# A change to a kernel

A Trainium2 kernel in raw Bass. Each change is traced through the code before it is run; then its result is given, and at the end why.

## The inputs

From the reference program:

~~~python
D_MODEL = 2048
BATCH = 1
SEQ = 256
DEPTH = 2
EXPAND = 2
D_INNER = EXPAND * D_MODEL
CONV_K = 4
EPS = 1e-6
LRU_WIDTH = D_INNER // 2
LRU_BLOCKS = 16
LRU_BLOCK = LRU_WIDTH // LRU_BLOCKS
LRU_C = 8.0
MLSTM_WIDTH = D_INNER - LRU_WIDTH
MLSTM_HEADS = 4
MLSTM_DV = MLSTM_WIDTH // MLSTM_HEADS
MLSTM_DQK = MLSTM_DV // 2
MLSTM_CHUNK = 64
MLSTM_GATE_IN = MLSTM_HEADS * (2 * MLSTM_DQK + MLSTM_DV)
EVEN_IN = LRU_WIDTH + MLSTM_WIDTH + D_INNER
SSD_HEADDIM = 64
SSD_HEADS = D_INNER // SSD_HEADDIM
SSD_GROUPS = 8
SSD_HPG = SSD_HEADS // SSD_GROUPS
SSD_STATE = 128
SSD_CHUNK = 128
SSD_CONV_DIM = D_INNER + 2 * SSD_GROUPS * SSD_STATE
SSD_IN = D_INNER + SSD_CONV_DIM + SSD_HEADS
N_EVEN = (DEPTH + 1) // 2
N_ODD = DEPTH // 2
DEPTH_2 = 1
D_SSM = 1024
SSM_GROUP = 16
N_SSM_GROUPS = D_SSM // SSM_GROUP
SSM_STATE = 64
SSM_DT_MIN = 1e-3
SSM_DT_MAX = 1e-1
GLA_HEADS = 4
GLA_DK = 128
GLA_DV = 256
GLA_GATE_RANK = 16
GLA_GATE_NORM = 16.0
GLA_CHUNK = 32
DIFF_HEADS = 4
def setup_inputs(seed=0):
    out = dict(first_inputs(seed))
    for name, value in second_inputs(seed + 1).items():
        if name != "x":
            out[name + "_2"] = value
    return out
def setup_inputs(seed=0):
    import zlib
    import numpy as np
    out = dict(_drawn_inputs(seed))
    spreads = {}
    factors = {'e_lru_ba': 8.0, 'e_lru_bx': 6.327, 'diff_lam_q1_2': 3.238}
    for name, (base, spread) in spreads.items():
        noise = np.random.default_rng([zlib.crc32(name.encode()), seed]).standard_normal(out[name].shape)
        drawn = base * np.exp(spread * noise) if base else spread * noise
        out[name] = __import__('jax').numpy.asarray(drawn.astype(out[name].dtype))
    for name, factor in factors.items():
        out[name] = (out[name] * factor).astype(out[name].dtype)
    return out
~~~

## The kernel

This version passes the check below. Parts that the changes do not touch are left out, as marked.

~~~python
from collections import namedtuple
from contextlib import ExitStack
import numpy as np
from concourse import mybir
F32 = mybir.dt.float32
F32R = mybir.dt.float32r
ACT = mybir.ActivationFunctionType
ALU = mybir.AluOpType
AX = mybir.AxisListType.X
MUL, ADD, SUB, MAX, MIN = ALU.mult, ALU.add, ALU.subtract, ALU.max, ALU.min
UB = 8
# ... lines 12 to 17 stand in the diff
    ("lru_lam", 16), ("conv_m_w", 64), ("conv_m_b", 16), ("b_if", 1), ("m_norm", 16),
    ("o_norm", 16), ("o_conv_w", 192), ("o_conv_b", 48), ("dt_bias", 1), ("a_log", 1),
    ("d_skip", 32), ("gnorm", 32), ("final_norm", 16), ("norm_mix", 16), ("a_re", 32),
    ("a_im", 32), ("log_dt", 32), ("ssm_d", 8), ("gla_b", 4), ("gla_norm", 2),
# ... lines 22 to 30 left out
SHP = [("ident", 128), ("ones", 128), ("mask", 384), ("gmask", 128), ("creset", 256), ("cmask", 8)]
# ... lines 32 to 37 left out
Tile = namedtuple("Tile", "kind args w c width x form")
Part = namedtuple("Part", "tile ks first last")
Go = namedtuple("Go", "chain args")
End = namedtuple("End", "chain args")
# ... lines 42 to 48 stand in the diff
}
def tile(kind, args, w, c, x="xn", width=128, form="f"):
    return Tile(kind, args, w, c, width, x, form)
def whole(t, kt):
    return Part(t, list(range(kt)), True, True)
def plan():
# ... lines 55 to 57 left out
    for k in range(16):
        if k < 15:
            p.append(Now("norm0", (k + 1,)))
        if k == 15:
            p.append(Now("consts", ()))
            p.append(Now("nend", (0,)))
# ... lines 64 to 107 left out
            p.append(whole(tile("xv", (g, s), "o_w_in", cols_[s]), 16))
# ... lines 109 to 115 left out
            p.append(whole(tile("zs", (g, j), "o_w_in", 512 * g + 128 * j), 16))
# ... lines 117 to 159 left out
        p.append(whole(tile("db", (n,), "diff_w_br_2", 128 * n, "dos"), 8))
# ... lines 161 to 237 left out
class Lane:
    def __init__(self, e, sem, marks):
        self.e, self.sem, self.n, self.marks, self.met = e, sem, 0, marks, {}
    def one(self, *names):
        self.n += 1
        for name in names:
            self.marks[name] = (self.sem, self.n)
        return self.sem, 1
    def note(self, name):
        self.marks[name] = (self.sem, self.n)
    @property
    def last(self):
        return self.sem, self.n
    def wait_ge(self, sem, n):
        if self.met.get(sem.name, 0) < n:
            self.met[sem.name] = n
            self.e.wait_ge(sem, n)
class Dry:
    def _none(self, *args, **kwargs):
# ... lines 257 to 259 left out
class Map:
    def __init__(self, nc, base, end):
        self.nc, self.at, self.end = nc, base, end
    def __call__(self, name, cols, dt=F32, rows=128):
        t = self.nc.alloc_sbuf_tensor_at(name, [rows, cols], dt, offset=self.at)
        self.at += (cols * 4 + 31) // 32 * 32
        assert self.at <= self.end, (name, self.at, self.end)
        return t[:, :]
def v3(ap, a):
# ... lines 269 to 275 stand in the diff
        end = nc.sbuf_usable_end
        fx = Map(nc, base, end)
        RAW = v3(fx("RAW", NRAW * UB * 128), NRAW)
        WH = v3(fx("WH", NW * UB * 128, F32R), NW)
        WL = v3(fx("WL", NW * UB * 128, F32R), NW)
        XN = v3(fx("XN", 16 * 512, F32R), 16)
        CV = fx("CV", NVEC)
        CS = fx("CS", NSHP)
        RSB = fx("RSB", 256)
        SQF = fx("SQ", 1024)
# ... lines 286 to 293 stand in the diff
        YS1 = v3(m("YS1", 32 * 512, F32R), 32)
        OZ = v3(m("OZ", 16 * 256), 16)
        w1 = m.at
# ... lines 297 to 310 left out
        ROWS = [m(f"ROW{i}", 256, rows=4) for i in range(6)]
        ONER = m("ONER", 256, rows=4)
        top_at = (end - 2304) // 32 * 32
        m = Map(nc, top_at, end)
        RC = m("RC", 512, rows=4)
# ... lines 316 to 318 left out
        ZBb = [v3(m(f"ZB{i}", 512), 2) for i in range(2)]
# ... lines 320 to 333 left out
        SPT = [m(f"SPt{i}", 16) for i in range(3)]
        m = Map(nc, XT, end)
        TMP = v3(m("TMP", 512), 2)
# ... lines 337 to 353 stand in the diff
        XP = v3(m("XP", 6 * 259), 6)
        RT = [XV1[0:64, i, :] for i in range(4)]
        ONE64 = XV1[0:64, 4, :]
# ... lines 357 to 366 left out
        DBI = m("DBI", 1024)
# ... lines 368 to 387 left out
        GQ = [m(f"GQ{i}", 256) for i in range(2)]
        GK = [m(f"GK{i}", 256) for i in range(2)]
# ... lines 390 to 397 left out
        ALR = m("ALR", 256, rows=16)
        WG = m("WG", 512, rows=16)
# ... lines 400 to 415 left out
        PS = [ctx.enter_context(nc.psum_tensor(f"ps{i}", [128, 512], F32))[:, :] for i in range(8)]
        def sem(name):
            return ctx.enter_context(nc.semaphore(name))
# ... lines 419 to 425 stand in the diff
        marks = {n: (s, 16) for n, s in dma_in.items()}
        where = {}
        counted = []
        def at(*name):
            return marks[name if name in marks else name[0]] if counted else (sp_none, 0)
        def bank(*user):
            return PS[where[user]] if counted else PS[0]
        def cv(name, c, n=1, rows=slice(0, 128)):
            return CV[rows, VOFF[name] + c:VOFF[name] + c + n]
        def cs(name, n=None, c=0, rows=slice(0, 128)):
            w = dict(SHP)[name]
            return CS[rows, SOFF[name] + c:SOFF[name] + c + (n or w)]
        ident, ones = cs("ident"), cs("ones")
        LAYER = {"e_w_in": 0, "o_w_in": 1, "w_in_2": 2, "ffn_w_up_2": 3}
        def tensor(e):
            pe = Lane(e, pe_done, marks)
            rings = {"main": [0, 1, 2, 3], "side": [4, 5, 6, 7], "y": []}
            turn = {"main": 0, "side": 0, "y": 0}
# ... lines 444 to 446 left out
            def take(ring, *user):
                ids = rings[ring]
                while ids[turn[ring] % len(ids)] in kept:
                    turn[ring] += 1
                b = ids[turn[ring] % len(ids)]
                turn[ring] += 1
                if b in holder:
                    pe.wait_ge(*at("free", *holder[b]))
                holder[b] = user
                where[user] = b
                return PS[b]
            def mm(dst, l, r, start=True, stop=True):
                return pe.e.matmul(dst, l, r, start=start, stop=stop, skip_group_check=True)
            def moving(t, k):
# ... lines 461 to 463 left out
                if t.x == "xc":
                    pe.wait_ge(*at("xc", t.args[0]))
                    return XCS[t.args[0] % 2][:, k, :]
                if t.x == "xm":
                    pe.wait_ge(*at("xmr", t.args[0]))
                    return XMS[t.args[0] % 2][:, k, :]
                if t.x == "lru":
                    pe.wait_ge(*at("xll", t.args[0]))
# ... lines 472 to 493 left out
            def block(t, k, start, stop):
                id_ = (t.kind,) + t.args
                if start:
                    open_[id_] = [take("main", *id_)]
                    if t.form == "t":
                        open_[id_].append(take("main", *id_, "b"))
# ... lines 500 to 514 left out
                        mm(banks[s], xh, h, start, False)
                        mm(banks[s], xh, l, False, False)
                        i = mm(banks[s], xl, h, False, stop)
                    blk[0] += 4
# ... lines 519 to 526 stand in the diff
                if L == 2:
                    pe.wait_ge(*at("sq1", L, 15))
                    mm(take("side", "nsum1", L)[:, 0:256], ones, RS1).then_inc(*pe.one(("nsum1", L)))
            def gate(kt, src):
                if gates_n[0] == 0:
                    take("side", "gates")
                    kept.add(holder_of("gates"))
                    pe.wait_ge(*at("wif"))
                i = mm(PS[holder_of("gates")][0:36, 0:256], WIF[:, kt, :], src, gates_n[0] == 0, gates_n[0] == 31)
# ... lines 536 to 543 left out
            def k_(h, j, s):
# ... lines 545 to 547 left out
            def v(h, j, s):
# ... lines 549 to 552 left out
                if gates_n[0] == 32:
                    i.then_inc(*pe.one(("gates",)))
                b = take("side", "vt", h, j)
                pe.e.transpose(b[:, 0:128], VF[:, j, 0:128], ident)
                pe.e.transpose(b[:, 128:256], VF[:, j, 128:256], ident).then_inc(*pe.one(("vt", h, j)))
            def gates(s):
                if s == 1:
                    kept.discard(holder_of("gates"))
                if s == 3:
# ... lines 562 to 564 left out
                    mm(b[:, 4:8], ROWS[2][:, 128:256], ident[0:4, 0:4]).then_inc(*pe.one(("gt",)))
            def heads(s):
                h, s = divmod(s, 12)
                Q, K, VT = QKV[h]
                if s == 0:
                    b0 = take("side", "at0", h)
                    pe.wait_ge(*at("rc"))
                    mm(b0, ident[0:4, h:h + 1].to_broadcast([4, 128]), RC).then_inc(*pe.one(("at0", h)))
                    b1 = take("side", "at1", h)
# ... lines 574 to 577 left out
                    mm(b1[:, 256:384], K[:, 1, 128:256], Q[:, 1, 128:256], False, True).then_inc(*pe.one(("at1", h)))
                if s == 4:
# ... lines 580 to 583 left out
                    for n in range(2):
                        bn = take("side", "atn", h, n)
# ... lines 586 to 590 left out
                if s == 7:
                    b = take("side", "ats", h)
                    pe.wait_ge(*at("hsq", h))
                    mm(b[:, 0:256], ones, SQ[:, 0, 0:256]).then_inc(*pe.one(("ats", h)))
            def dts(s):
                if s == 4:
                    b = take("side", "dtt")
                    pe.wait_ge(*at("csx"))
                    idn = ident[0:64, 0:64]
                    pe.e.transpose(b[:, 0:64], CSX[:, 0:128], idn)
                    pe.e.transpose(b[:, 64:128], CSX[:, 128:256], idn)
                    pe.e.transpose(b[:, 128:192], DTR[:, 0:128], idn)
                    pe.e.transpose(b[:, 192:256], DTR[:, 128:256], idn).then_inc(*pe.one(("dtt",)))
            def ssd(g, s):
                B_, C_, XS_ = XV[g % 2][:, 0, :], XV[g % 2][:, 1, :], XV[g % 2][:, 2:6, :]
                if s == 0:
                    b = take("side", "cb", g)
                    pe.wait_ge(*at("xvs", g))
                    mm(b[:, 0:256], B_[:, 0:128], C_)
                    mm(b[:, 256:384], B_[:, 128:256], C_[:, 128:256]).then_inc(*pe.one(("cb", g)))
                    for t in range(2):
                        b = take("side", "xt", g, t)
# ... lines 613 to 628 stand in the diff
                    b = PS[holder_of("yb", g, e_ // 4)]
                    c, r, d = 256 * ((e_ % 4) // 2), 64 * (e_ % 2), DB[e_ % 3]
                    pe.wait_ge(*at("msk", g, e_))
# ... lines 632 to 641 stand in the diff
            def rst():
                b = take("side", "rst")
                pe.wait_ge(*at("rs", 2))
                mm(b[:, 0:1], RSB[0:1, 0:128], ones[0:1, 0:1])
                mm(b[:, 1:2], RSB[0:1, 128:256], ones[0:1, 0:1]).then_inc(*pe.one(("rst0",)))
            def ring3():
                rings.update(main=[0, 1, 2], side=[3, 4, 5, 6], y=[7])
            def ring4():
                rings.update(main=[0, 1, 2, 3], side=[4, 5, 6, 7], y=[])
            def s5(s):
                for n, r in s5_tiles(s):
                    ft, q_ = n // 4, n % 4
                    rows = slice(32 * q_, 32 * q_ + 32)
                    if r == 0:
                        b = take("side", "bu", n)
                        pe.wait_ge(*at("us", ft))
                        pe.wait_ge(*at("b1"))
                        pe.wait_ge(*at("b2"))
                        mm(b[:, 0:256], BR[rows, ft, :], US[rows, ft, :])
                        mm(b[:, 256:512], BI[rows, ft, :], US[rows, ft, :]).then_inc(*pe.one(("bu", n)))
                    if r == 6:
                        if q_ == 0:
                            take("y", "sy", ft)
# ... lines 665 to 667 left out
                        mm(b[rows, 0:256], CR[:, n, :], HH[:, 0, :], True, False)
                        mm(b[rows, 0:256], CI[:, n, :], HH[:, 1, :], False, True).then_inc(*pe.one(("sy", n)))
            def dec(h, s):
                if s == 3:
                    b = take("side", "dec", h)
                    pe.wait_ge(*at("wg"))
# ... lines 674 to 717 left out
            def diff(h, s):
                Q, VT = DQ[h % 2], DVT[h // 2]
                if s == 0:
                    for j in range(2):
                        b = take("side", "ds", h, j)
# ... lines 723 to 725 left out
                if s == 3:
                    b = take("side", "dw", h)
                    pe.wait_ge(*at("dsw", h))
                    pe.e.transpose(b[:, 0:128], DS[0][:, 256:384], ident)
                    pe.e.transpose(b[:, 128:256], DS[0][:, 0:128], ident)
                    pe.e.transpose(b[:, 256:384], DS[0][:, 128:256], ident).then_inc(*pe.one(("dw", h)))
                if s == 4:
                    b = take("side", "do", h)
# ... lines 734 to 743 left out
                if s == 6:
                    b = take("side", "dnm", h)
                    pe.wait_ge(*at("dsq", h))
                    mm(b[:, 0:256], ones, SQ[:, 0, 0:256]).then_inc(*pe.one(("dnm", h)))
            def last():
                pe.wait_ge(*at("sq", 4, 15))
                mm(take("side", "nsum", 4)[:, 0:256], ones, RSB).then_inc(*pe.one(("nsum", 4)))
# ... lines 751 to 757 stand in the diff
            act = Lane(e, act_done, marks)
            def fn(dst, src, f, *names, bias=0.0, scale=1.0, accum=None):
                act.wait_ge(*act.last)
                if accum is None:
                    act.e.activation(dst, src, f, bias=bias, scale=scale).then_inc(*act.one(*names))
                else:
                    act.e.activation(dst, src, f, bias=bias, scale=scale, accum_out=accum).then_inc(*act.one(*names))
            def unit(u):
                for w in range(u + NW - 1 if u else 0, min(u + NW, NUNITS)):
# ... lines 767 to 769 left out
                    act.e.activation(WH[:, w % NW, :], RAW[:, w % NRAW, :], ACT.Copy).then_inc(*act.one(("wh", w)))
# ... lines 771 to 777 left out
            def norm_tile(L, k, x, tmp):
# ... lines 779 to 782 left out
                fn(XN[:, k, 0:256], tmp[:, k % 2, :], ACT.Copy, ("xh", L, k))
# ... lines 784 to 786 left out
            def rsqrt(dst, src, n, *names):
                fn(dst, src, ACT.Ln, bias=EPSC, scale=1.0 / n)
                fn(dst, dst, ACT.Exp, *names, scale=-0.5)
            def nend(L):
# ... lines 791 to 805 left out
            def k_(h, j, s):
                if s == 0:
                    act.wait_ge(*at("tile", "k", h, j))
                    fn(QKV[h][1][:, j, :], bank("k", h, j)[:, 0:256], ACT.Copy, ("kd", h, j), ("free", "k", h, j),
                       scale=0.0625)
# ... lines 811 to 818 left out
            def gates(s):
                GI, FX, L1, L2, L3, GC = ROWS
                if s == 0:
                    act.wait_ge(*at("gates"))
                    fn(GI, bank("gates")[0:4, 0:256], ACT.Identity, bias=cv("b_if", 0, rows=slice(0, 4)))
                    fn(FX, bank("gates")[32:36, 0:256], ACT.Identity, ("gfx",), ("free", "gates"),
                       bias=cv("b_if", 0, rows=slice(32, 36)))
# ... lines 826 to 861 left out
            def ix(j, s):
                act.wait_ge(*at("tile", "ix", j))
                fn(IB[:, j % 2, :], bank("ix", j)[:, 0:256], ACT.Sigmoid, ("ixd", j), ("free", "ix", j),
                   bias=cv("lru_bx", j))
            def tail(p, s):
# ... lines 867 to 883 left out
            def heads(s):
# ... lines 885 to 890 left out
                if s == 2:
                    act.wait_ge(*at("ebm", h))
                    fn(EB[:, 0:256], EB[:, 0:256], ACT.Exp, bias=AT[:, h:h + 1])
                    fn(EB[:, 256:384], EB[:, 256:384], ACT.Exp, ("ebe", h), bias=AT[:, 4 + h:5 + h])
# ... lines 895 to 901 left out
                if s == 9:
                    act.wait_ge(*at("hn", h))
                    fn(YS1[:, 16 + 4 * h:20 + 4 * h, 0:256], HB, ACT.Copy, ("yhh", h))
            def eo(n, s):
                norm_tile(1, n, X, TMP)
            def dts(s):
                if s == 0:
                    act.wait_ge(*at("dtb"))
                    fn(RT[1], RT[0], ACT.Abs)
                    fn(RT[1], RT[1], ACT.Exp, ("dt1",), scale=-1.0)
                    fn(EA, cv("a_log", 0, rows=slice(0, 64)), ACT.Exp, ("ea",))
                if s == 1:
                    act.wait_ge(*at("dt2"))
                    fn(DTR, RT[2], ACT.Ln, ("dt3",))
            def xv(g, s_, s):
                if s_ == 5:
                    act.wait_ge(*at("xvc", g))
                    fn(XV[g % 2], XV[g % 2], ACT.Silu, ("xvs", g))
            def zs(g, j, s):
                if j == 3:
# ... lines 922 to 951 stand in the diff
                norm_tile(2, n, X, TMP)
            def s5c(s):
                lr, dt, mag, th, r, s1, c1, den, fr_, fi_ = P1
                if s == 0:
                    act.wait_ge(*at("tile", "u", 0))
                    fn(dt, cv("log_dt", 0, 32), ACT.Exp, ("sdt",))
                if s == 1:
                    act.wait_ge(*at("smag"))
                    fn(mag, mag, ACT.Exp, ("smg",))
                if s == 2:
                    act.wait_ge(*at("sth"))
                    fn(s1, th, ACT.Sin)
                    fn(c1, th, ACT.Sin, ("ssin",), scale=0.5)
            def gv(n, s):
                act.wait_ge(*at("tile", "gv", n))
                act.wait_ge(*at("rst"))
                fn(GVT[n][:, 0, :], bank("gv", n), ACT.Copy, ("free", "gv", n), scale=RST[:, 0:1])
                fn(GVT[n][:, 1, :], bank("gv", n, "b"), ACT.Copy, ("gvt", n), ("free", "gv", n, "b"), scale=RST[:, 1:2])
            def dv(n, s):
                act.wait_ge(*at("tile", "dv", n))
                fn(DVT[n][:, 0, :], bank("dv", n), ACT.Copy, ("free", "dv", n), scale=RST[:, 0:1])
                fn(DVT[n][:, 1, :], bank("dv", n, "b"), ACT.Copy, ("dvt", n), ("free", "dv", n, "b"), scale=RST[:, 1:2])
            def dec(h, s):
                GE1, DL = GE1s[h % 2], DLs[h % 2]
                if s == 4:
# ... lines 977 to 981 left out
                    fn(GE1, bank("dec", h)[:, 0:256], ACT.Identity, ("free", "dec", h), bias=cv("gla_b", h))
# ... lines 983 to 992 left out
            def gla(h, s):
# ... lines 994 to 996 left out
                if s == 2:
# ... lines 998 to 1001 left out
                    for c in range(7):
                        fn(KTM[:, c, :], b[:, 128 * (c // 4):128 * (c // 4) + 128], ACT.Copy, ("ktm", h),
                           scale=cs("cmask", 1, c % 4))
# ... lines 1005 to 1082 left out
            def last():
# ... lines 1084 to 1086 left out
            act.wait_ge(*at("cv"))
            act.wait_ge(*at("cs"))
# ... lines 1089 to 1094 left out
        def vector(e):
            dve = Lane(e, dve_done, marks)
            def tt(dst, a, b, op, *names):
                dve.wait_ge(*dve.last)
                dve.e.tensor_tensor(dst, a, b, op).then_inc(*dve.one(*names))
            def ts(dst, a, s1, s2, o0, o1, *names):
                dve.wait_ge(*dve.last)
                if s2 is None:
                    dve.e.tensor_scalar(dst, a, s1, None, o0).then_inc(*dve.one(*names))
                else:
                    dve.e.tensor_scalar(dst, a, s1, s2, o0, o1).then_inc(*dve.one(*names))
            def stt(dst, a, s, b, o0, o1, *names):
                dve.wait_ge(*dve.last)
                dve.e.scalar_tensor_tensor(out=dst, in0=a, scalar=s, in1=b, op0=o0, op1=o1).then_inc(*dve.one(*names))
            def copy(dst, src, *names):
                dve.wait_ge(*dve.last)
                dve.e.tensor_copy(dst, src).then_inc(*dve.one(*names))
            def fill(dst, x, *names):
                dve.wait_ge(*dve.last)
                dve.e.memset(dst, x).then_inc(*dve.one(*names))
            def recip(dst, src, *names):
                dve.wait_ge(*dve.last)
                dve.e.reciprocal(dst, src).then_inc(*dve.one(*names))
            def scan(dst, a, b, init, o0, o1, *names):
                dve.wait_ge(*dve.last)
                dve.e.tensor_tensor_scan(dst, a, b, init, o0, o1).then_inc(*dve.one(*names))
            def rmax(dst, src, *names):
                dve.wait_ge(*dve.last)
# ... lines 1123 to 1133 left out
            def evac(dst, L, *id_, more=(), rows=slice(0, 128)):
                dve.wait_ge(*at("tile", *id_))
                dve.wait_ge(*at("rs", L))
                tt(dst, bank(*id_)[rows, 0:256], RSB[rows, :], MUL, ("free",) + id_, *more)
            def conv(dst, src, w, b, taps, *names):
                ts(dst, src[:, taps - 1:taps + 255], w(taps - 1), b, MUL, ADD)
                for t in range(taps - 2, -1, -1):
                    stt(dst, src[:, t:t + 256], w(t), dst, MUL, ADD, *(names if t == 0 else ()))
# ... lines 1142 to 1144 left out
            def norm_tile(L, k, x, tmp, w):
                t = tmp[:, k % 2, :]
                if L == 2:
                    ts(t, x[:, k, :], cv("final_norm", k), None, MUL, None, ("xf", L, k))
                    dve.wait_ge(*at("sq1r", L, k))
                    ts(t, t, cv(w, k), None, MUL, None, ("xw", L, k))
                else:
                    ts(t, x[:, k, :], cv(w, k), None, MUL, None, ("xw", L, k))
# ... lines 1153 to 1159 left out
            def softplus_mid(t1, t2):
                ts(t2, t1, 1.0, None, ADD, None)
            def softplus_end(dst, x, t1, t2, *names):
                ts(t2, t2, -1.0, 1e-30, ADD, ADD)
                recip(t2, t2)
                stt(dst, dst, 1e-30, t2, ADD, MUL)
# ... lines 1166 to 1173 stand in the diff
                    if h == 0:
                        for i in range(2):
                            if j == 0:
# ... lines 1177 to 1182 left out
                    conv(XMC[:, j, :], XMP[p][:, j, :], lambda t: cv("conv_m_w", 16 * t + c), cv("conv_m_b", c), 4,
# ... lines 1184 to 1189 left out
            def q(h, j, s):
                if s == 0:
                    dve.wait_ge(*at("tile", "q", h, j))
                    copy(QKV[h][0][:, j, :], bank("q", h, j)[:, 0:256], ("qd", h, j), ("free", "q", h, j))
            def v(h, j, s):
                if s == 0:
# ... lines 1196 to 1198 left out
                    copy(VF[:, j, :], bank("v", h, j)[:, 0:256], ("vf", h, j), ("free", "v", h, j))
            def gates(s):
# ... lines 1201 to 1222 left out
            def z(j, s):
                if s == 0:
                    evac(ZQ[:, j % 4, :], 0, "z", j, more=[("zq", j)])
                if s == 1 and j % 4 == 3:
                    dve.wait_ge(*at("zs", j // 4))
# ... lines 1228 to 1255 left out
            def tail(p, s):
# ... lines 1257 to 1274 left out
            def heads(s):
# ... lines 1276 to 1287 left out
                if s == 5:
# ... lines 1289 to 1295 left out
                    for n in range(2):
                        dve.wait_ge(*at("atn", h, n))
                        tt(HB[:, 2 * n:2 * n + 2, :], v3(bank("atn", h, n), 2), DN.unsqueeze(1).to_broadcast([128, 2, 256]),
                           MUL, ("hb", h), ("free", "atn", h, n))
                if s == 9:
                    dve.wait_ge(*at("rsh", h))
                    for j in range(4):
                        stt(HB[:, j, :], HB[:, j, :], cv("m_norm", 4 * h + j), RS2, MUL, MUL)
# ... lines 1304 to 1307 left out
            def project(L, kind, n, load, w):
                dve.wait_ge(*at("tile", kind, n))
                dve.wait_ge(*at(load))
                tt(X[:, n, :], X[:, n, :], bank(kind, n)[:, 0:256], ADD, ("free", kind, n))
                norm_tile(L, n, X, TMP, w)
            def eo(n, s):
                project(1, "eo", n, "x1", "o_norm")
            def dt(s):
                dve.wait_ge(*at("st1"))
                evac(RT[0], 1, "dt", rows=slice(0, 64))
            def dts(s):
                if s == 0:
                    ts(RT[0], RT[0], cv("dt_bias", 0, rows=slice(0, 64)), None, ADD, None, ("dtb",))
                    fill(ONE64, 1.0)
                    fill(XP[:, :, 0:3], 0.0)
                if s == 1:
                    softplus_wait = at("ea")
                    dve.wait_ge(*softplus_wait)
                    ts(RT[2], RT[1], 1.0, None, ADD, None, ("dt2",))
                if s == 2:
                    dve.wait_ge(*at("dt3"))
# ... lines 1329 to 1340 stand in the diff
                evac(XP[:, s_, 3:259], 1, "xv", g, s_)
# ... lines 1342 to 1347 stand in the diff
                if s == 0:
                    if g:
                        dve.wait_ge(*at("ymm", g - 1, 7))
                    dve.wait_ge(*at("dts"))
                    for t in range(2):
                        dve.wait_ge(*at("xt", g, t))
# ... lines 1354 to 1365 stand in the diff
                    for n in range(2):
                        b = bank("yb", g, n)
                        for j in range(2):
                            q_ = 2 * n + j
                            stt(YB[:, q_, :], XS_[:, q_, :], cv("d_skip", 4 * g + q_), b[:, 256 * j:256 * j + 256],
# ... lines 1371 to 1381 stand in the diff
                project(2, "oo", n, "x2", "norm_mix")
            def nend2():
                dve.wait_ge(*at("rsa", 2))
                dve.wait_ge(*at("nsum1", 2))
                copy(RS1, RSB)
# ... lines 1387 to 1390 left out
            def rst():
                dve.wait_ge(*at("rst0"))
                copy(RST, bank("rst")[:, 0:2], ("rst",), ("free", "rst"))
            def nx(s):
                for k in range(4 * s, 4 * s + 4):
                    stt(X[:, k, :], X[:, k, :], cv("final_norm", k), RS1, MUL, MUL, ("nx", s))
            def s5c(s):
                lr, dt, mag, th, r, s1, c1, den, fr_, fi_ = P1
                li = cv("a_im", 0, 32)
                if s == 0:
                    ts(lr, cv("a_re", 0, 32), -1e-4, None, MIN, None)
# ... lines 1402 to 1404 left out
                    ts(r, th, 1.0 / TWO_PI, 12582912.0, MUL, ADD)
                    ts(r, r, -12582912.0, None, ADD, None)
                if s == 1:
                    ts(c1, r, -6.28125, None, MUL, None)
                    tt(th, th, c1, ADD)
                    stt(th, r, -0.0019350051879882812, th, MUL, ADD)
                    stt(th, r, -3.0199160505063e-07, th, MUL, ADD)
                    ts(th, th, 3.1415925, -3.1415925, MIN, MAX, ("sth",))
# ... lines 1413 to 1442 left out
                if s == 6:
                    dve.wait_ge(*at("c1"))
                    dve.wait_ge(*at("c2"))
# ... lines 1446 to 1452 left out
            def u(j, s):
                if j == 2:
                    dve.wait_ge(*at("st2"))
# ... lines 1456 to 1473 left out
            def gla(h, s):
                q_, k_, GE1, DL = GQ[h % 2], GK[h % 2], GE1s[h % 2], DLs[h % 2]
# ... lines 1476 to 1527 left out
            def diff(h, s):
                if s == 1:
                    bias = DBI[:, 256 * h:256 * h + 256]
                    dve.wait_ge(*at("db"))
# ... lines 1532 to 1548 left out
            def s5(s):
                for n, r in s5_tiles(s):
# ... lines 1551 to 1553 left out
                    c2 = cc.unsqueeze(1).to_broadcast([128, 2, 256])
# ... lines 1555 to 1589 left out
            def db(n, s):
                if n == 0:
                    dve.wait_ge(*at("do", 1))
                dve.wait_ge(*at("tile", "db", n))
# ... lines 1594 to 1635 left out
            def last():
# ... lines 1637 to 1640 left out
            dve.wait_ge(*at("cv"))
            dve.wait_ge(*at("cs"))
            walk(lambda t, k, a, b: None, unit, {
                "norm0": norm0, "consts": consts, "xm": xm, "q": q, "v": v, "gates": gates, "z": z, "lru0": lru0,
                "lruc": lruc, "xl": xl, "zl": zl, "tail": tail, "heads": heads, "eo": eo, "dt": dt, "dts": dts, "xv": xv,
                "zs": zs, "ssd": ssd, "oo": oo, "nend2": nend2, "rst": rst, "nx": nx, "s5c": s5c, "u": u, "al": al,
                "gq": gq, "gk": gk, "gr": gr, "dec": dec, "gla": gla, "lam": lam, "dq": dq, "diff": diff, "s5": s5,
                "g12": g12, "gb": gb, "db": db, "g0": g0, "gg": gg, "gl": gl, "wo": wo, "ffn0": ffn0, "up": up, "dn": dn,
                "last": last})
        def gpsimd(e):
            pool = Lane(e, pool_done, marks)
            def tt(dst, a, b, op, *names):
                pool.wait_ge(*pool.last)
                pool.e.tensor_tensor(dst, a, b, op).then_inc(*pool.one(*names))
            def fill(dst, x, *names):
                pool.wait_ge(*pool.last)
# ... lines 1657 to 1670 left out
            def heads(s):
                h, s = divmod(s, 12)
                if s == 5:
# ... lines 1674 to 1680 stand in the diff
                if s == 9:
                    pool.wait_ge(*at("gsqr", h))
                    tt(SQ[:, 0, 0:256], SQ[:, 0, 0:256], SQ[:, 0, 256:512], ADD, ("gsq", h))
# ... lines 1684 to 1687 left out
            def phases(b, r):
# ... lines 1689 to 1700 left out
                Cq = PW[:, 0, l, a].unsqueeze(2).to_broadcast([128, 2, q])
                Sq = PW[:, 1, l, a].unsqueeze(2).to_broadcast([128, 2, q])
# ... lines 1703 to 1710 left out
            def s5(s):
                for n, r in s5_tiles(s):
# ... lines 1713 to 1715 left out
                    if r == 2:
                        pool.wait_ge(*at("bx", n))
                        tt(BS, BS, ss.unsqueeze(1).to_broadcast([128, 2, 256]), MUL, ("bsm", n))
# ... lines 1719 to 1725 left out
            walk(lambda t, k, a, b: None, lambda u: None, {
                "norm0": lambda k: squares(0, k), "eo": lambda n, s: squares(1, n), "oo": lambda n, s: squares(2, n),
                "wo": lambda n, s: squares(3, n), "dn": lambda n, s: squares(4, n), "heads": heads, "ssd": ssd,
                "gla": gla, "diff": diff, "s5": s5})
        def sync(e):
            sp = Lane(e, sp_none, marks)
            def load(dst, src, name):
                sp.e.dma_start(dst, src).then_inc(dma_in[name], 16)
            def raw(w):
                if w < NUNITS:
                    sp.e.dma_start(RAW[:, w % NRAW, :], args["w"][w]).then_inc(raw_in[w % NRAW], 16)
            def unit(u):
                for w in range(u + NW - 2 if u else 0, min(u + NW - 1, NUNITS)):
                    sp.wait_ge(*at("wl", w))
                    raw(w + NRAW)
            def x0(q):
                load(X0[:, 4 * q:4 * q + 4, :], args["x"][:, 4 * q:4 * q + 4, :], f"x0{q}")
            def x1():
                sp.wait_ge(*at("ysh", 3))
                load(X, args["x"], "x1")
# ... lines 1746 to 1751 stand in the diff
                sp.wait_ge(*at("xvc", 7))
                load(X, scratch, "x2")
            def s5l():
                sp.wait_ge(*at("rs", 2))
                load(BR, args["b_re"], "b1")
                load(BI, args["b_im"], "b2")
                load(CRR, args["c_re"], "c1")
                load(CIR, args["c_im"], "c2")
            def st2():
                sp.wait_ge(*at("nx", 3))
                load(scratch, X, "st2")
            def wg():
                sp.wait_ge(*at("cc"))
                load(WG, args["w_gate"], "wg")
            def dbl():
                sp.wait_ge(*at("go", 3))
                load(DBI, args["dbias"], "db")
            def x3():
                sp.wait_ge(*at("zsd"))
                sp.wait_ge(*at("st2"))
                load(X, scratch, "x3")
            def last():
                for i in range(4):
                    sp.wait_ge(*at("fin", i))
                    sp.e.dma_start(out[:, 4 * i:4 * i + 4, :], X[:, 4 * i:4 * i + 4, :]).then_inc(out_done, 16)
                sp.wait_ge(out_done, 64)
            load(CV, args["vec"], "cv")
            x0(0)
            load(CS, args["shp"], "cs")
            load(WIF, args["w_if"], "wif")
            raw(0)
            x0(1)
            x0(2)
            raw(1)
            x0(3)
# ... lines 1787 to 1793 stand in the diff
        block = ctx.enter_context(nc.Block())
        block.tensor(tensor)
        block.scalar(scalar)
# ... lines 1797 to 1857 left out
def host_arrays(I, order):
    I = {k: np.asarray(v) for k, v in I.items()}
    x = np.ascontiguousarray(I["x"][0].T.reshape(16, 128, 256).transpose(1, 0, 2))
    wif = I["e_w_if"][0].reshape(32, 128, 8).transpose(1, 0, 2)
    w_if = np.zeros((128, 32, 36), np.float32)
    w_if[:, :, 0:4] = wif[:, :, 0:4]
    w_if[:, :, 32:36] = wif[:, :, 4:8]
# ... lines 1865 to 1879 left out
           "w_if": (128, 32, 36), "w_gate": (16, 512), "w": (NUNITS, 128, UB * 128),
           "b_re": (128, 8, 128), "b_im": (128, 8, 128), "c_re": (128, 32, 32), "c_im": (128, 32, 32)}
def program(nc):
# ... lines 1883 to 1889 stand in the diff
    nc = _bacc.Bacc("TRN2", target_bir_lowering=False, num_devices=1)
    program(nc)
    arrays = {f"in_{n}": np.ascontiguousarray(a) for n, a in host_arrays(inputs, ORDER).items()}
# ... lines 1893 to 1895 left out
~~~

## The check

Each version is built for the chip and then run in the instruction-level simulator with its race detector on. The run must end, and the outputs must be finite and agree with the reference within bounds. A version can fail by a data race, a semaphore race, a deadlock, NaN or inf, wrong values, a read of memory that it has not written, or a refusal by the build. The simulator fills memory that was never written with NaN and refuses most reads of bytes that still belong to an earlier tile.

## Change 1, to the kernel above

~~~diff
--- before.py
+++ after.py
@@ -12,6 +12,7 @@
 NRAW = 4
 NW = 4
 NEG = -1.0e30
+NCSB = 5
 TWO_PI = 6.283185307179586
 VEC = [
     ("e_norm", 16), ("conv_l_w", 64), ("conv_l_b", 16), ("lru_ba", 16), ("lru_bx", 16),
@@ -42,7 +43,7 @@
 Now = namedtuple("Now", "step args")
 STEPS = {
     "xm": 2, "q": 2, "k": 2, "v": 2, "o": 1, "gates": 5, "z": 2, "lruc": 3, "xl": 2, "zl": 1, "ra": 1, "ix": 1,
-    "tail": 6, "heads": 48, "eo": 1, "dt": 1, "dts": 6, "xv": 1, "zs": 1, "ssd": 17, "oo": 1, "nx": 4,
+    "tail": 6, "heads": 48, "eo": 1, "dt": 1, "dts": 6, "xv": 1, "zs": 1, "ssd": 16, "oo": 1, "nx": 4,
     "s5c": 7, "u": 1, "al": 1, "gv": 1, "gq": 1, "gk": 1, "gr": 1, "dec": 7, "gla": 14, "lam": 3,
     "dv": 1, "dq": 1, "diff": 10, "g12": 1, "gb": 1, "db": 1, "g0": 1, "gg": 1, "gl": 2, "s5": 181, "wo": 1,
     "up": 3, "dn": 1,
@@ -269,7 +270,7 @@
     return ap.rearrange("p (a b) -> p a b", a=a)
 def flat(ap):
     return ap.rearrange("p a b -> p (a b)")
-def build(nc, args, out, scratch):
+def build(nc, args, out, scratch, sums):
     ctx = ExitStack()
     with ctx:
         base = (nc.sbuf_base + 31) // 32 * 32
@@ -286,8 +287,7 @@
         SQ, SQ4 = v3(SQF, 2), v3(SQF, 4)
         RS1 = fx("RS1", 256)
         RST = fx("RST", 2)
-        identr = fx("identr", 128, F32R)
-        maskr = fx("maskr", 384, F32R)
+        TRI = fx("TRI", 384)
         EPSC = fx("epsc", 1)
         R0 = fx.at
         m = Map(nc, R0, end)
@@ -337,17 +337,17 @@
         X = v3(m("X", 16 * 256), 16)
         m = Map(nc, R0, end)
         YS2 = v3(m("YS2", 32 * 512, F32R), 32)
-        CSX = m("CSX", 384, rows=64)
-        DTR = m("DTR", 256, rows=64)
-        NCST = m("NCST", 128)
+        CST = m("CST", 128)
         DTT = m("DTT", 128)
         ZB = v3(m("ZB2", 4 * 256), 4)
+        CSX, DTR = ZB[0:64, 0, :], ZB[0:64, 1, :]
         XDT = v3(m("XDT", 1024), 2)
         CBm = m("CBm", 384)
         DB = [m(f"DB{i}", 384) for i in range(3)]
         YB = v3(m("YB", 1024), 4)
         RS3 = m("RS3", 256)
         XV1 = v3(m("XV1", 6 * 256), 6)
+        CSB = [m(f"CSB{i}", 256) for i in range(NCSB)]
         assert m.at <= XT + 2048
         m = Map(nc, XT + 2048, end)
         XV = [v3(m("XV0", 6 * 256), 6), XV1]
@@ -419,7 +419,8 @@
         pe_done, dve_done, act_done, pool_done = [sem(n) for n in ("pe_done", "dve_done", "act_done", "pool_done")]
         sp_none = sem("sp_none")
         raw_in = [sem(f"raw_in{i}") for i in range(NRAW)]
-        loads = ["cv", "cs", "wif", "x1", "st1", "x2", "st2", "b1", "b2", "c1", "c2", "wg", "db", "x3"]
+        csb_in = [sem(f"csb_in{i}") for i in range(NCSB)]
+        loads = ["cst", "cv", "cs", "wif", "x1", "st1", "x2", "st2", "b1", "b2", "c1", "c2", "wg", "db", "x3"]
         loads += [f"x0{q}" for q in range(4)]
         dma_in = {n: sem(f"in_{n}") for n in loads}
         out_done = sem("out_done")
@@ -519,8 +520,6 @@
                 names = ([("used", u)] if blk[0] % UB == 0 else []) + ([("tile",) + id_] if stop else [])
                 if names:
                     i.then_inc(*pe.one(*names))
-            def consts():
-                pe.wait_ge(*at("maskr"))
             def nend(L):
                 pe.wait_ge(*at("sq", L, 15))
                 mm(take("side", "nsum", L)[:, 0:256], ones, RSB).then_inc(*pe.one(("nsum", L)))
@@ -613,16 +612,8 @@
                         for j in range(4):
                             i = pe.e.transpose(b[:, 128 * j:128 * j + 128], XS_[:, j, 128 * t:128 * t + 128], ident)
                         i.then_inc(*pe.one(("xt", g, t)))
-                if 1 <= s <= 8:
-                    e_ = s - 1
-                    h = 8 * g + e_
-                    b = take("side", "bc", g, e_)
-                    pe.wait_ge(*at("dts"))
-                    mm(b[:, 0:384], identr, maskr, True, False)
-                    mm(b[:, 0:384], ident[0:64, h:h + 1].to_broadcast([64, 128]), CSX, False, True).then_inc(
-                        *pe.one(("bc", g, e_)))
-                if 4 <= s <= 11:
-                    e_ = s - 4
+                if 3 <= s <= 10:
+                    e_ = s - 3
                     if e_ % 4 == 0:
                         take("side", "yb", g, e_ // 4)
                         kept.add(holder_of("yb", g, e_ // 4))
@@ -632,10 +623,10 @@
                     mm(b[r:r + 64, c:c + 256], XDT[:, 0, 64 * e_:64 * e_ + 64], d[:, 0:256], True, False)
                     mm(b[r:r + 64, c + 128:c + 256], XDT[:, 1, 64 * e_:64 * e_ + 64], d[:, 256:384], False,
                        True).then_inc(*pe.one(("ymm", g, e_)))
-                if s == 12:
+                if s == 11:
                     kept.discard(holder_of("yb", g, 0))
                     kept.discard(holder_of("yb", g, 1))
-                if s == 14:
+                if s == 13:
                     b = take("side", "y2s", g)
                     pe.wait_ge(*at("ysq", g))
                     mm(b[:, 0:256], ones, SQ[:, 0, 0:256]).then_inc(*pe.one(("y2s", g)))
@@ -751,7 +742,7 @@
             pe.wait_ge(*at("cv"))
             pe.wait_ge(*at("cs"))
             walk(block, lambda u: None, {
-                "consts": consts, "nend": nend, "q": q, "k": k_, "v": v, "gates": gates, "heads": heads, "dts": dts,
+                "nend": nend, "q": q, "k": k_, "v": v, "gates": gates, "heads": heads, "dts": dts,
                 "ssd": ssd, "rst": rst, "ring3": ring3, "ring4": ring4, "s5": s5, "dec": dec, "gla": gla, "lam": lam,
                 "diff": diff, "last": last})
         def scalar(e):
@@ -922,30 +913,26 @@
                     act.wait_ge(*at("zsr", g))
                     fn(ZB, ZB, ACT.Silu, ("zsd_", g))
             def ssd(g, s):
-                if s == 0:
-                    act.wait_ge(*at("cb", g))
-                    if g:
-                        act.wait_ge(*at("msk", g - 1, 7))
-                    fn(CBm, bank("cb", g)[:, 0:384], ACT.Copy, ("cbm", g), ("free", "cb", g))
-                if 2 <= s <= 9:
-                    e_ = s - 2
-                    h, d, b = 8 * g + e_, DB[e_ % 3], bank("bc", g, e_)
-                    act.wait_ge(*at("bc", g, e_))
+                if 1 <= s <= 8:
+                    e_ = s - 1
+                    h, d = 8 * g + e_, DB[e_ % 3]
+                    b = CSB[h % NCSB]
+                    act.wait_ge(csb_in[h % NCSB], 16 * (h // NCSB + 1))
                     if 8 * g + e_ > 2:
                         p = 8 * g + e_
                         back = [x for x in range(p - 8, p) if x >= 0 and (x % 8) % 3 == e_ % 3][-1]
                         act.wait_ge(*at("ymm", back // 8, back % 8))
-                    fn(d[:, 0:256], b[:, 0:256], ACT.Exp, bias=NCST[:, h:h + 1])
-                    fn(d[:, 256:384], b[:, 256:384], ACT.Exp, ("dec_", g, e_), ("free", "bc", g, e_),
-                       bias=NCST[:, 64 + h:65 + h])
-                if s == 13:
+                    fn(d[:, 0:256], b, ACT.Relu, bias=CST[:, h:h + 1], scale=-1.0)
+                    fn(d[:, 256:384], b[:, 128:256], ACT.Relu, ("csr", g, e_), bias=CST[:, 64 + h:65 + h], scale=-1.0)
+                    fn(d, d, ACT.Exp, ("dec_", g, e_), scale=-1.0)
+                if s == 12:
                     act.wait_ge(*at("yz", g))
                     for w in range(2):
                         fn(SQ[:, w, :], flat(YB[:, 2 * w:2 * w + 2, :]), ACT.Square, ("ysqr", g))
-                if s == 14:
+                if s == 13:
                     act.wait_ge(*at("y2s", g))
                     rsqrt(RS3, bank("y2s", g)[:, 0:256], 512, ("rsy", g), ("free", "y2s", g))
-                if s == 15:
+                if s == 14:
                     act.wait_ge(*at("yn", g))
                     fn(YS2[:, 4 * g:4 * g + 4, 0:256], YB, ACT.Copy, ("y2h", g))
             def oo(n, s):
@@ -1166,8 +1153,7 @@
                 tt(dst, dst, t1, MUL)
                 stt(dst, x, 0.0, dst, MAX, ADD, *names)
             def consts():
-                copy(identr, ident)
-                copy(maskr, cs("mask"), ("maskr",))
+                ts(TRI, cs("mask"), 0.0, None, ALU.is_ge, None)
             def xm(h, j, s):
                 p, c = h % 2, 4 * h + j
                 if s == 0:
@@ -1329,12 +1315,11 @@
                     softplus_end(DTR, RT[0], RT[1], RT[2])
                 if s == 3:
                     ts(RT[3], DTR, EA, -1.0, MUL, MUL)
-                    scan(CSX[:, 0:256], ONE64, RT[3], 0.0, MUL, ADD)
-                    copy(CSX[:, 256:384], CSX[:, 128:256], ("csx",))
+                    scan(CSX, ONE64, RT[3], 0.0, MUL, ADD, ("csx",))
                 if s == 5:
                     dve.wait_ge(*at("dtt"))
                     b = bank("dtt")
-                    ts(NCST, b[:, 0:128], -1.0, None, MUL, None)
+                    copy(CST, b[:, 0:128])
                     copy(DTT, b[:, 128:256], ("dts",), ("free", "dtt"))
             def xv(g, s_, s):
                 c = [32 + g, 40 + g, 4 * g, 4 * g + 1, 4 * g + 2, 4 * g + 3][s_]
@@ -1342,6 +1327,8 @@
                 conv(XV[g % 2][:, s_, :], XP[:, s_, :], lambda t: cv("o_conv_w", 48 * t + c), cv("o_conv_b", c), 4,
                      ("xvc", g))
             def zs(g, j, s):
+                if g == 0 and j == 0:
+                    dve.wait_ge(*at("cst"))
                 evac(ZB[:, j, :], 1, "zs", g, j, more=[("zsr", g)])
             def ssd(g, s):
                 XS_ = XV[g % 2][:, 2:6, :]
@@ -1354,12 +1341,13 @@
                         d = DTT[:, 64 * t + 8 * g:64 * t + 8 * g + 8].unsqueeze(2).to_broadcast([128, 8, 64])
                         tt(XDT[:, t, :].rearrange("p (h d) -> p h d", h=8),
                            bank("xt", g, t).rearrange("p (h d) -> p h d", h=8), d, MUL, ("free", "xt", g, t))
-                if 3 <= s <= 10:
-                    e_ = s - 3
+                    dve.wait_ge(*at("cb", g))
+                    tt(CBm, bank("cb", g)[:, 0:384], TRI, MUL, ("free", "cb", g))
+                if 2 <= s <= 9:
+                    e_ = s - 2
                     dve.wait_ge(*at("dec_", g, e_))
-                    dve.wait_ge(*at("cbm", g))
                     tt(DB[e_ % 3], DB[e_ % 3], CBm, MUL, ("msk", g, e_))
-                if s == 12:
+                if s == 11:
                     if g:
                         dve.wait_ge(*at("y2h", g - 1))
                     dve.wait_ge(*at("ymm", g, 7))
@@ -1371,11 +1359,11 @@
                                 MUL, ADD, ("free", "yb", g, n))
                     dve.wait_ge(*at("zsd_", g))
                     tt(YB, YB, ZB, MUL, ("yz", g))
-                if s == 15:
+                if s == 14:
                     dve.wait_ge(*at("rsy", g))
                     for j in range(4):
                         stt(YB[:, j, :], YB[:, j, :], cv("gnorm", 4 * g + j), RS3, MUL, MUL, ("yn", g))
-                if s == 16:
+                if s == 15:
                     dve.wait_ge(*at("y2h", g))
                     rest(YS2[:, 4 * g:4 * g + 4, :], YB, ("y2", g))
             def oo(n, s):
@@ -1674,7 +1662,7 @@
                     pool.wait_ge(*at("hsqr", h))
                     halves(("hsq", h))
             def ssd(g, s):
-                if s == 13:
+                if s == 12:
                     pool.wait_ge(*at("ysqr", g))
                     halves(("ysq", g))
             def gla(h, s):
@@ -1746,6 +1734,23 @@
             def st1():
                 sp.wait_ge(*at("xw", 1, 15))
                 load(scratch, X, "st1")
+            def csb(h):
+                if h < 64:
+                    sp.e.dma_start(CSB[h % NCSB], sums[h:h + 1, :].to_broadcast([128, 256])).then_inc(csb_in[h % NCSB], 16)
+            def dts(s):
+                if s == 4:
+                    sp.wait_ge(*at("csx"))
+                    load(sums, CSX, "cst")
+                if s == 5:
+                    sp.wait_ge(*at("cst"))
+                    sp.wait_ge(*at("st1"))
+                    for h in range(NCSB):
+                        csb(h)
+            def ssd(g, s):
+                if 1 <= s <= 8:
+                    e_ = s - 1
+                    sp.wait_ge(*at("csr", g, e_))
+                    csb(8 * g + e_ + NCSB)
             def x2():
                 sp.wait_ge(*at("st1"))
                 sp.wait_ge(*at("free", "yb", 6, 1))
@@ -1787,7 +1792,7 @@
             raw(2)
             raw(3)
             walk(lambda t, k, a, b: None, unit, {
-                "x1": x1, "st1": st1, "x2": x2, "s5l": s5l, "st2": st2, "wg": wg, "dbl": dbl, "x3": x3, "last": last})
+                "x1": x1, "st1": st1, "dts": dts, "ssd": ssd, "x2": x2, "s5l": s5l, "st2": st2, "wg": wg, "dbl": dbl, "x3": x3, "last": last})
         for engine in (tensor, scalar, vector, gpsimd, sync):
             engine(Dry())
         counted.append(True)
@@ -1883,7 +1888,8 @@
     args = {n: nc.dram_tensor(f"in_{n}", s, F32, kind="ExternalInput").ap() for n, s in _SHAPES.items()}
     out = nc.dram_tensor("out_0", (128, 16, 256), F32, kind="ExternalOutput").ap()
     scratch = nc.dram_tensor("scratch_0", (128, 16, 256), F32).ap()
-    build(nc, args, out, scratch)
+    sums = nc.dram_tensor("sums_0", (64, 256), F32).ap()
+    build(nc, args, out, scratch, sums)
 def kernel(**inputs):
     import concourse.bacc as _bacc
     from concourse.bass_utils import run_bass_kernel_spmd as _run
~~~

### Trace

1. The hunks in order.
- `NCSB = 5`; "ssd" goes from 17 to 16 steps; `build` gains `sums`, a DRAM tensor (64, 256).
- `identr` and `maskr` (512 columns) are replaced by `TRI` (384 columns), so `R0` moves down 512 bytes.
- The R0 map drops `CSX`, `DTR`, `NCST` and adds `CST` and five `CSB` of 256 columns. `CSX` and `DTR` now alias `ZB[0:64, 0]` and `ZB[0:64, 1]`.
- New semaphores: `csb_in[0..4]` and "cst".
- Tensor: the `consts` wait and the "bc" matmuls go; steps shift by one.
- Scalar: the `CBm` copy goes; Relu, Relu, Exp read `CSB` and `CST`.
- Vector: `TRI` is built, `CST` is copied, `zs` waits on "cst", `CBm` is formed in `ssd` step 0.
- GpSimd: a step shift. Sync: the store of `CSX` to `sums` and broadcast loads into `CSB`.

2. Space. The map loses 384 + 256 + 128 columns (3072 bytes) and gains 128 + 1280 columns (5632 bytes), a net gain of 2560 bytes, from a start 512 bytes lower. The line defining `XT` is left out, so `assert m.at <= XT + 2048` cannot be summed.

3. Does the `CSB` ring count correctly? Head h uses slot h % 5. The prologue loads h = 0..4. `act.wait_ge(csb_in[h % NCSB], 16 * (h // NCSB + 1))` gives 16 for h = 0 (slot 0), 32 for h = 5 (slot 0), 112 for h = 33 (slot 3, seventh load), and 208 for h = 63 (slot 3, loads 3, 8, ..., 63, thirteen in all). `csb(h + 5)` is issued after `sp.wait_ge(*at("csr", g, e_))`, the mark on the second Relu, which is the last read of slot h % 5. The first Relu completed earlier, because `fn` waits on `act.last`. Each semaphore therefore has one DMA in flight, and `if h < 64` stops at h = 63. Only the source of the broadcast repeats, which the Trainium skill, "DMA: Bandwidth & Descriptors", allows.

4. The DRAM round trip. The store waits on "csx", the scan. The loads follow `sp.wait_ge(*at("cst"))`, the store's full 16. The bytes of `CSB` lie at the top of the map, near `XT`, where `TMP` and then `X` sit. `sp.wait_ge(*at("st1"))` covers the store of `X`, itself after ("xw", 1, 15), and "csx" follows every earlier VectorE instruction. Whether `CSB[4]` meets a later reader of `TMP` depends on the left-out value of `XT`.

5. Is `x2` ordered against `CSB`? It waits on ("xvc", 7) and ("free", "yb", 6, 1), so group 7 still reads `CSB` while `X` is loaded. `TMP` is 512 columns, 2048 bytes, at `XT`, so `X` starts at `XT + 2048`. The assert keeps `CSB` below that address, and step 4's concern about `X` overlap is closed by the same line.

6. The alias `CSX`, `DTR` on `ZB`. The writer is `evac(ZB[:, 0, :], ...)` in `zs(0, 0)`. The readers of `CSX` are the store and the TensorE transposes marked "dtt". The new wait covers the store. The transposes of `CSX` and `DTR` need a second order. `dve.wait_ge(*at("dtt"))` stands in `dts` step 5, and `evac` waits on ("tile", "zs", 0, j), a TensorE mark. Either covers it if `dts` steps 4 and 5 precede the first `zs` tile in the walk. In the plan the six `xv` tiles precede the `zs` tiles and `dts` has six steps; the lines fixing the interleave are left out. ScalarE's write `fn(DTR, RT[2], ACT.Ln, ("dt3",))` is waited on before `softplus_end`. The Silu on `ZB` waits on ("zsr", g), which is later still.

7. Who writes `CST` before ScalarE reads it? `copy(CST, b[:, 0:128])` on VectorE in `dts` step 5, just before the mark "dts". The old order ran through the removed block: `pe.wait_ge(*at("dts"))`, then ("bc", g, e_), then ScalarE's wait on "bc". ScalarE's old wait on ("cb", g) is gone too. For h = 0, 1, 2 the printed `ssd` waits only on `csb_in`. That chain runs csb_in, "cst", "csx", and the scan comes before the copy, so it does not order the read.

8. Does another ScalarE wait close it? `xv(0, 5)` waits on ("xvc", 0), the latest mark being the last conv of group 0, and `zs(0, 3)` waits on ("zsr", 0), the fourth evac. Both are VectorE marks, and every VectorE helper waits on `dve.last`, so they cover the copy if `dts` step 5 is earlier in the walk. `ssd(0, 0)` on TensorE waits on ("xvs", 0), and the Silu of `xv(0, 5)` precedes ScalarE's `ssd(0, 1)` if it is earlier in the walk. VectorE's `ssd(0, 0)` has `dve.wait_ge(*at("dts"))` on its own mark, so "dts" is emitted before the `ssd` chain starts. That alone does not place it before the last "xvc" mark. With six `dts` steps beside six `xv` tiles, then four `zs` tiles, the order is tight but plausible. The deciding plan lines are not printed, so this stays a possibility.

9. The first write of `DB`. For p > 2 ScalarE waits on "ymm" of the previous user of the slot: p = 8 gives x in 0..7 with x % 3 == 0, last 6; p = 63 (e_ = 7, slot 1) gives x % 8 = 4, x = 60. The in-place Exp follows both Relus through `act.last`.

10. `CBm` on VectorE. The write follows ("msk", g - 1, 7) on the same lane through `dve.last`, which replaces the removed ScalarE wait. The instruction has one PSUM input and one SBUF input, which is legal. TensorE reads of `XDT` are ordered through "msk", later on that lane. `TRI` is written in `consts` on the same lane after the wait on "cs".

11. Values. The old factor was exp(mask + cs_t - cs_s). The new one is exp(-relu(cs_s - cs_t)), times `TRI` through `CBm`. The cumulative sum decreases, so for t >= s the Relu passes cs_s - cs_t and the factor is unchanged. For t < s it is 1, and `TRI` zeroes it, given a mask of 0 or a large negative value, as its additive use implies. `b[:, 128:256]` with `CST[:, 64 + h]` matches the removed copy of `CSX[:, 128:256]`. No infinity can arise.

12. Step order and banks. ScalarE at s = e_ + 1, VectorE at e_ + 2, TensorE at e_ + 3; ScalarE's "ymm" wait for e_ - 3 was emitted at s = e_. The tail runs 11, 12, 13, 14, 15 within 16 steps. "cb" and both "xt" banks are freed in step 0, before "yb" is taken at steps 3 and 7, and `take` waits on "free". In its `ssd` steps Sync waits only on ScalarE's "csr", whose load was issued five heads earlier, so no cycle appears there.

13. Weighing. No fault is certain from the printed lines. The riskiest new access is ScalarE's bias read of `CST` at h = 0, which lost the "dts" wait. It is closed by `act.wait_ge(*at("xvc", g))` provided `dts` step 5 precedes that mark. Next come the `ZB` alias, closed by the "cst" and "dtt" waits, and the space assert. The forecast is a pass, with a data race on `CST` as the likeliest alternative.

Verdict before the run: it passes the check (chance of passing: 62 in 100).

### Result

The version passed the check. It also gave the right result on a Trainium2 chip.

## Why change 1 passed

A near version produced NaN or inf:

~~~text
NonfiniteError: dt.float32@CSB0_128_set:[[256, 128], [1, 256]]_acted has 788 nonfinite elements, 2.40478515625%
~~~

From that version to this one:

~~~diff
--- before.py
+++ after.py
@@ -338,5 +338,5 @@
         m = Map(nc, R0, end)
         YS2 = v3(m("YS2", 32 * 512, F32R), 32)
-        NCST = m("NCST", 128)
+        CST = m("CST", 128)
         DTT = m("DTT", 128)
         ZB = v3(m("ZB2", 4 * 256), 4)
@@ -923,6 +923,7 @@
                         back = [x for x in range(p - 8, p) if x >= 0 and (x % 8) % 3 == e_ % 3][-1]
                         act.wait_ge(*at("ymm", back // 8, back % 8))
-                    fn(d[:, 0:256], b, ACT.Exp, bias=NCST[:, h:h + 1])
-                    fn(d[:, 256:384], b[:, 128:256], ACT.Exp, ("dec_", g, e_), bias=NCST[:, 64 + h:65 + h])
+                    fn(d[:, 0:256], b, ACT.Relu, bias=CST[:, h:h + 1], scale=-1.0)
+                    fn(d[:, 256:384], b[:, 128:256], ACT.Relu, ("csr", g, e_), bias=CST[:, 64 + h:65 + h], scale=-1.0)
+                    fn(d, d, ACT.Exp, ("dec_", g, e_), scale=-1.0)
                 if s == 12:
                     act.wait_ge(*at("yz", g))
@@ -1319,5 +1320,5 @@
                     dve.wait_ge(*at("dtt"))
                     b = bank("dtt")
-                    ts(NCST, b[:, 0:128], -1.0, None, MUL, None)
+                    copy(CST, b[:, 0:128])
                     copy(DTT, b[:, 128:256], ("dts",), ("free", "dtt"))
             def xv(g, s_, s):
@@ -1346,5 +1347,5 @@
                     e_ = s - 2
                     dve.wait_ge(*at("dec_", g, e_))
-                    stt(DB[e_ % 3], DB[e_ % 3], 1.0, CBm, MIN, MUL, ("msk", g, e_))
+                    tt(DB[e_ % 3], DB[e_ % 3], CBm, MUL, ("msk", g, e_))
                 if s == 11:
                     if g:
@@ -1749,5 +1750,5 @@
                 if 1 <= s <= 8:
                     e_ = s - 1
-                    sp.wait_ge(*at("dec_", g, e_))
+                    sp.wait_ge(*at("csr", g, e_))
                     csb(8 * g + e_ + NCSB)
             def x2():
~~~

The fragile place is the exponent of the decay factor. The removed matmul `mm(b[:, 0:384], identr, maskr, True, False)` added the mask before ScalarE's `Exp`, so masked positions likely entered it far below zero. The change moves masking to a later multiply by `TRI`, inside `CBm`, so `Exp` now sees the masked positions too.

The near version ran `fn(d[:, 0:256], b, ACT.Exp, bias=NCST[:, h:h + 1])`, which is exp(cs_t - cs_s). `CSX` scans `RT[3]`, which `ts(RT[3], DTR, EA, -1.0, MUL, MUL)` makes non-positive, so cs falls along t. For t < s the exponent is positive and overflows fp32 once the gap is large enough. The message fits: it names the activation result of `CSB0` over 128 × 256 = 32768 elements, 788 of them nonfinite, which is 2.405 %. The clamp `stt(..., 1.0, CBm, MIN, MUL, ...)` came only after both `Exp` instructions, on VectorE, behind the wait on "dec_".

The rule comes from the message: a nonfinite activation result ends the run, whatever follows it. On a chip the `MIN` would likely have turned inf into 1 (not run).

Here `fn(d[:, 0:256], b, ACT.Relu, bias=CST[:, h:h + 1], scale=-1.0)` yields relu(cs_s - cs_t), and `fn(d, d, ACT.Exp, ("dec_", g, e_), scale=-1.0)` gets an argument of at most 0. The factor stays in [0, 1], so the plain multiply by `CBm` is safe.

The trace in hindsight. Step 11 decided it: the Relu bounds the exponent at 0, the line the near version lacked. The last step ranked the `CST` read above it. Steps 2, 4, 6 and 8 rested on left-out lines, the value of `XT` and the plan's interleave; step 11 inferred the mask's values from their additive use. Step 5 closed only the overlap with `X`; the overlap of `CSB` with `TMP` stayed open. The pass settles these: the space assert held at build, and the race detector reported nothing on `CST`, on the `ZB` alias or on `CSB` against `TMP`. The agreement with the reference bears out `TRI`.

To carry over. When a change moves a causal mask from an addition before `Exp` to a multiply after it, work out the sign and size of the exponent at the masked positions and look for a bound ahead of the `Exp`. A clamp placed after it leaves an inf in the activation's result, which ended the near version's run.
